# A change to a kernel

A Trainium2 kernel in raw Bass. Each change is traced through the code before it is run; then its result is given, and at the end why.

## The inputs

From the reference program:

~~~python
D_MODEL = 1024
BATCH = 1
SEQ = 256
DEPTH = 2
GRID_W = 64
CTX_LEN = 256
N_MIXERS = 3
EPS = 1e-6
ROPE_BASE = 10000.0
Q_BLOCK = 128
N_MOD = 6
MLA_HEADS = 8
MLA_NOPE = 128
MLA_ROPE = 64
MLA_V = 128
MLA_Q_RANK = 384
MLA_KV_RANK = 256
HG_HEADS = 8
HG_DK = D_MODEL // HG_HEADS
HG_DV = D_MODEL // HG_HEADS
HG_CHUNK = 64
DF_HEADS = 8
DF_DQK = D_MODEL // (2 * DF_HEADS)
DF_DV = 2 * DF_DQK
D_FF = -(-(8 * D_MODEL) // (3 * 256)) * 256
N_MLA = (DEPTH + N_MIXERS - 1) // N_MIXERS
N_HG = (DEPTH + N_MIXERS - 2) // N_MIXERS
N_DF = DEPTH // N_MIXERS
A_HEADS = 8
A_KV_HEADS = 2
A_GROUP = A_HEADS // A_KV_HEADS
A_HEAD_DIM = 64
A_WIDTH = A_HEADS * A_HEAD_DIM
A_KV_WIDTH = A_KV_HEADS * A_HEAD_DIM
A_SCALE = A_HEAD_DIM ** -0.5
ROPE_THETA = 10000.0
ROPE_FREQS = A_HEAD_DIM // 4
B_GROUPS = 4
B_WIDTH = D_MODEL // 2
B_GROUP_DIM = B_WIDTH // B_GROUPS
POOL_WINDOWS = (2, 4, 8, 16)
EVEN_IN = A_WIDTH + 2 * A_KV_WIDTH + B_WIDTH
EVEN_OUT = A_WIDTH + B_WIDTH
C_HEADS = 16
def setup_inputs(seed=0):
    out = dict(first_inputs(seed))
    for name, value in second_inputs(seed + 1).items():
        if name != "x":
            out[name + "_2"] = value
    return out
def setup_inputs(seed=0):
    import zlib
    import numpy as np
    out = dict(_drawn_inputs(seed))
    spreads = {}
    factors = {'norm1_w': 4.713,
     'norm2_w': 5.658,
     'mla_q_norm_w': 8.0,
     'mla_kv_norm_w': 8.0,
     'mla_qn_w': 8.0,
     'mla_qr_w': 8.0,
     'mla_kn_w': 8.0,
     'mla_kr_w': 8.0,
     'hg_o_norm_w': 25.567,
     'a_q_gain_2': 64.0,
     'a_k_gain_2': 63.711,
     'na_rel_bias_2': 27.593,
     'moe_b_group_2': 64.0,
     'moe_b_expert_2': 58.384,
     'ctx_2': 4.573,
     'c_ctx_2': 5.497,
     'ada_b_2': 8.0,
     'norm_mix_g_2': 6.349,
     'norm_ffn_g_2': 8.0,
     'pool_w_2': 4.028,
     'pool_scale_2': 8.0,
     'odd_w_in_2': 3.927,
     'odd_w_out_2': 3.906,
     'moe_w_group_2': 6.681,
     'moe_w_expert_2': 6.608,
     'moe_w1_2': 6.276,
     'moe_w3_2': 5.834,
     'moe_w2_2': 5.814}
    for name, (base, spread) in spreads.items():
        noise = np.random.default_rng([zlib.crc32(name.encode()), seed]).standard_normal(out[name].shape)
        drawn = base * np.exp(spread * noise) if base else spread * noise
        out[name] = jnp.asarray(drawn.astype(out[name].dtype))
    for name, factor in factors.items():
        out[name] = (out[name] * factor).astype(out[name].dtype)
    return out
~~~

## The kernel

This version passes the check below. Parts that the changes do not touch are left out, as marked.

~~~python
import math
from collections import namedtuple
import numpy as np
import concourse.bass as bass
from concourse import mybir
F32 = mybir.dt.float32
I32 = mybir.dt.int32
ALU = mybir.AluOpType
ACT = mybir.ActivationFunctionType
AX = mybir.AxisListType
P = 128
D = 1024
KD = D // P
S = 256
# ... lines 15 to 39 left out
VECS = [("norm1", 2 * KD), ("norm2", 2 * KD), ("mla_q", 3), ("mla_kv", 2), ("mla_qn", 1), ("mla_qr", 1),
        ("mla_kn", 1), ("mla_kr", 1), ("hg_o", 1), ("hg_lb", 4 * KD), ("mix", 2 * KD), ("ffn", 2 * KD),
# ... lines 42 to 75 left out
    where = np.where(q[:, None] < 32, tok[None, :] // GRID, tok[None, :] % GRID).astype(np.float32)
    angle = where * freq[q % 16][:, None]
    cos, sin = np.ones((P, T)), np.zeros((P, T))
    cos[:, :S], sin[:, :S] = np.cos(angle), np.sin(angle)
    put("cos", cos)
    put("sin", sin)
    sign = np.where((np.arange(ROPE) // 16) % 2 == 0, -1.0, 1.0)
    by_row = cos[:ROPE, :S].T.reshape(2, P, ROPE), sin[:ROPE, :S].T.reshape(2, P, ROPE) * sign
    put("cos_rows", by_row[0].transpose(1, 0, 2))
    put("sin_rows", by_row[1].transpose(1, 0, 2))
    masks = np.zeros((2, P, 7, HD))
    q, t = p[:, None] % HD, np.arange(HD)[None, :]
    for l in range(6):
        w = 32 >> l
        same = q // (2 * w) == t // (2 * w)
        masks[0, :, l] = same & ((q // w) % 2 == 0) & ((t // w) % 2 == 1)
        masks[1, :, l] = same & ((q // w) % 2 == 1) & ((t // w) % 2 == 0)
    masks[:, :, 6] = q == t
    put("decay", masks.transpose(1, 0, 2, 3))
    start = np.clip(p % GRID - NA_COLS // 2, 0, GRID - NA_COLS)
    kc = tok % GRID
    inside = (kc[None, :] >= start[:, None]) & (kc[None, :] < start[:, None] + NA_COLS)
    put("near", np.where(inside, 0.0, NEG))
    pools = np.zeros((4, S, S), np.float32)
    for g, w in enumerate(POOLS):
        for t in range(S):
            lo, hi = max(t - w // 2, 0), min(t - w // 2 + w, S)
            pools[g, lo:hi, t] = np.float32(1) / np.float32(hi - lo)
            pools[g, t, t] -= 1
    put("pools", pools.reshape(4, 2, P, S).transpose(2, 0, 1, 3))
    put("slot", np.tile(np.arange(CAP), (P, 1)))
    put("prior", np.tile(np.arange(EPG, 0, -1), (P, 1)))
    put("rounds", np.tile(np.arange(8) * CAP, (P, 1)))
    put("stream", p[:, None] % 32 == np.arange(2)[None, :])
    put("eps", np.full((P, 1), EPS))
    put("token", p[:, None] + P * np.arange(NT)[None, :])
    return c
Boundary = namedtuple("Boundary", "sp pe act dve ready multiplied")
class Signal:
    def __init__(self, nc, name, base=FIRST):
        self.sem = nc.alloc_semaphore(name)
        self.base = base
    def at(self, n):
        return n + self.base
    def passed(self, n):
        self.base += n
class Chain:
    def __init__(self, eng, signal, turn=0, each=0):
        self.eng, self.counts, self.turn, self.each, self.n = eng, signal, turn, each, 0
    def __call__(self, ins):
        self.n += 1
        ins.then_inc(self.counts.sem, 1)
        self.eng.wait_ge(self.counts.sem, self.counts.at(self.turn * self.each + self.n))
def build(nc, io, out):
    act_, dve_, pe_ = nc.scalar, nc.vector, nc.tensor
    def sb(name, shape, dtype=F32):
        return nc.alloc_sbuf_tensor(name, shape, dtype)
    X = sb("X", [P, KD, T])
    A = sb("A", [P, KD, T])
    RING = sb("RING", [P, SLOTS, SLOT])
    BIG = sb("BIG", [P, FB * T])
    WORK = sb("WORK", [P, KD * T])
    MORE = sb("MORE", [P, KD * T])
    RS = sb("RS", [P, 5, T])
    ROOT, SIL = RS[:, 0:3, :], RS[:, 3:5, :]
    MODS = sb("MODS", [P, 4, 48, 2])
    GAIN = sb("GAIN", [P, 2, KD])
    CST = sb("CST", [P, NCON])
    V = sb("V", [P, NVEC])
    CS = sb("CS", [P, 2, KD, 32])
    SMALL = sb("SMALL", [P, 640])
# ... lines 147 to 153 stand in the diff
    def vec(name, a=0, b=None):
        x, y = VEC[name]
        return V[:, x + a:(y if b is None else x + b)]
    IDENT, ONES, PAIR, TURN, TRI = (con(n) for n in ("ident", "ones", "pair", "turn", "tri"))
    COS, SIN = con("cos"), con("sin")
    signals = {}
    def sig(name):
        if name not in signals:
            signals[name] = Signal(nc, name)
        return signals[name]
# ... lines 164 to 177 stand in the diff
                 "unit_rooted", "unit_normed", "unit_flipped", "unit_copied", "side_made", "mod_added",
                 "bounded", "q_made", "queried", "valued", "scanned", "level_exped", "read_in", "masked", "cross_made",
                 "cross_copied", "row_made", "row_kept", "row_squared", "row_summed", "row_rooted", "row_normed", "row_flipped", "row_copied",
                 "gains_in", "wide_in", "wide_silued", "dotted", "product_made", "out_squared", "out_rooted", "out_normed", "out_flipped", "out_copied",
                 "chunk_in0", "chunk_in1", "chunk_in2", "chunk_in3",
                 "xg_copied", "h_flipped", "h_copied", "y_copied", "weighed"):
        sig(name)
    def tile(s, k, n, at=0):
        return RING[:, s, at:at + k * n].rearrange("p (k n) -> p k n", k=k)
    def passed(**counts):
        for name, n in counts.items():
            signals[name].passed(n)
    def half(w):
        return slice(w * S, (w + 1) * S)
    with nc.Block() as block:
        @block.sync
        def _(sp):
            for s in signals.values():
                sp.sem_inc(s.sem, FIRST)
    def ada_of(layer):
        return io["ada_w"][layer] if layer == 0 else io["ada_rows"][layer - 1]
    def ada_bias(layer, at, n):
        x = VEC["ada_b"][0] + 48 * layer
        return V[:, bass.ds(at + x, n)].unsqueeze(2).broadcast_to([P, n, 2])
    def chunk_products(bank, layer, a, w):
        for k in range(4):
            last = pe_.matmul(PB[32 * k:32 * k + 32, bank, :], CS[:, layer // 2, 4 * a + k, :], w[:, k * T:(k + 1) * T],
                              start=a == 0, stop=a == 1)
        return last
    def chunk_flips(bank, at, row):
        for m in range(4):
            last = pe_.matmul(PB[:, bank, at + 2 * m:at + 2 * m + 2], row[:, m * P:(m + 1) * P], con("stream"),
                              start=True, stop=True)
        return last
    def opening(early):
        def spot(n):
            if n < 5:
                return BIG[:, n * SLOT:(n + 1) * SLOT]
            return MORE[:, (n - 5) * SLOT:(n - 4) * SLOT] if n < 7 else RING[:, 5, :]
        late = CON[LATE][0]
        ROW = RS[:, 1:5, :]
        items = [([X[:, k, :] for k in range(KD)], None, None, PB[:, 0, :], ONES, D, P)]
        with nc.Block() as block:
            @block.sync
            def _(sp):
                sp.dma_start(CS[:].rearrange("p a b c -> p (a b c)"), io["cvec"]).then_inc(sig("cvec_in").sem, 16)
                sp.dma_start(CST[:, 0:late], io["consts"]).then_inc(sig("consts_in").sem, 16)
                for w, name in enumerate(("xT", "ctxT")):
                    sp.dma_start(X[:, :, half(w)], io[name].rearrange("p (k t) -> p k t", k=KD)) \
                        .then_inc(sig("x_in").sem, 16)
                for c in range(4):
                    for a in range(2):
                        sp.dma_start(spot(2 * c + a), ada_of(0)[c, a]).then_inc(sig(f"chunk_in{c}").sem, 16)
                sp.dma_start(V[:], io["vecs"]).then_inc(sig("inputs_in").sem, 16)
                early(sp)
                sp.dma_start(CST[:, late:NCON], io["consts_late"]).then_inc(sig("late_in").sem, 16)
            @block.tensor
            def _(pe):
                pe.wait_ge(sig("consts_in").sem, sig("consts_in").at(16))
                for k in range(KD):
                    if k % 2 == 0:
                        pe.wait_ge(sig("squared").sem, sig("squared").at(k // 2 + 1))
                    else:
                        pe.wait_ge(sig("staged").sem, sig("staged").at(k // 2 + 1))
                    last = pe_.matmul(PB[:, 0, :], ONES, WORK[:, k * T:(k + 1) * T], start=k == 0, stop=k == KD - 1)
                last.then_inc(sig("summed").sem, 1)
                pe.wait_ge(sig("silued").sem, sig("silued").at(1))
                def turn_over(c):
                    pe.wait_ge(sig("drained").sem, sig("drained").at(c + 1))
                    chunk_flips(5, 8 * c, ROW[:, c, :]).then_inc(sig("mod_flipped").sem, 1)
                for c in range(4):
# ... lines 249 to 256 left out
            def _(act):
# ... lines 258 to 264 left out
                for c in range(4):
                    act.wait_ge(sig("chunk_made").sem, sig("chunk_made").at(c + 1))
                    act_.activation(ROW[:, c, :], PB[:, 1 + c, :], ACT.Copy).then_inc(sig("drained").sem, 1)
# ... lines 268 to 273 left out
            def _(dve):
# ... lines 275 to 285 left out
                chain(dve_.tensor_tensor(MODS[:, 0, 0:16, :], PB[:, 5, 0:32].rearrange("p (n w) -> p n w", w=2),
                                         vec("ada_b", 0, 16).unsqueeze(2).broadcast_to([P, 16, 2]), ALU.add))
                for w in range(2):
                    last = dve_.scalar_tensor_tensor(
                        out=GAIN[:, w, :], in0=MODS[:, 0, KD:2 * KD, w], scalar=1.0, in1=vec("norm1", 0, KD),
# ... lines 291 to 298 left out
        passed(cvec_in=16, consts_in=16, x_in=32, inputs_in=16, silued=1, squared=KD // 2, staged=KD // 2, summed=1,
               rooted=1, chunk_made=4, drained=4, mod_flipped=4, dve_step=2, spread=KD, gained=1, normed=1,
# ... lines 301 to 312 left out
    def boundary(product, gain, layer, shift, scale, t, free, rest):
# ... lines 314 to 318 left out
        if product:
            weights, nk, src, gate_layer, gate, tp = product
# ... lines 321 to 324 left out
        def sp_part(sp):
# ... lines 326 to 328 left out
            if product:
# ... lines 330 to 339 left out
        def pe_part(pe):
# ... lines 341 to 347 left out
            def add_squares(k):
                if product or k % 2 == 0:
                    pe.wait_ge(*of("squared", k + 1 if product else k // 2 + 1))
# ... lines 351 to 355 left out
            if product:
# ... lines 357 to 376 left out
        def act_part(act):
            act_.activation(SMALL[:, 639:640], con("eps"), ACT.Sqrt)
            for k in range(0, KD, 1 if product else 2):
                if product:
                    act.wait_ge(*of("added", k + 1))
# ... lines 382 to 390 left out
        def dve_part(dve):
            if not product:
# ... lines 393 to 400 left out
            if product:
                for m in range(KD):
# ... lines 403 to 407 left out
                    last.then_inc(sig("added").sem, 1)
# ... lines 409 to 419 left out
        def multiplied(eng):
            if product:
                eng.wait_ge(*of("product_made", KD))
        for s in range(2 if product else 0):
# ... lines 424 to 426 left out
        passed(product_made=KD if product else 0, added=KD if product else 0, squared=KD if product else KD // 2,
               staged=0 if product else KD // 2, summed=1, rooted=1, gained=1, inverted=1, spread=KD, normed=KD)
# ... lines 429 to 449 left out
    def feed_forward(join, w13, w2, layer, t, context=False, sides=()):
# ... lines 451 to 457 left out
        with nc.Block() as block:
# ... lines 459 to 477 left out
            def _(pe):
                def turn(i, first):
                    for s in range(2):
                        pe.wait_ge(loaded[s].sem, loaded[s].at(16 * (i + 1)))
                        pe.wait_ge(sig("h_made").sem, sig("h_made").at(2 * i + s - 1))
# ... lines 483 to 494 left out
            def _(act):
# ... lines 496 to 499 left out
                with act.Fori(0, turns) as i:
                    for s in range(2):
                        act.wait_ge(used[s].sem, used[s].at(i + 1))
                        act.wait_ge(sig("h_made").sem, sig("h_made").at(2 * i + s - 1))
                        act_.activation(SIL[:, s, 0:t], PB[:, 2 * s, 0:t], ACT.Silu).then_inc(sig("silu_made").sem, 1)
            @block.vector
            def _(dve):
# ... lines 507 to 531 left out
                with dve.Fori(0, turns) as i:
                    for s in range(2):
                        side_dots(shares[s], i + 1)
                        dve.wait_ge(sig("silu_made").sem, sig("silu_made").at(2 * i + s + 1))
                        dve_.tensor_tensor(hidden[:, 2 * i + s, 0:t], PB[:, 2 * s + 1, 0:t], SIL[:, s, 0:t],
                                           ALU.mult).then_inc(sig("h_made").sem, 1)
# ... lines 538 to 545 left out
        passed(silu_made=FB, h_made=FB, inputs_in=16 if context else 0)
# ... lines 547 to 623 left out
    def mla(gate_layer):
# ... lines 625 to 647 left out
        row, qr_row = vec("mla_row"), vec("qr_row")
# ... lines 649 to 660 left out
        with nc.Block() as block:
# ... lines 662 to 680 left out
            def _(pe):
# ... lines 682 to 774 left out
                def side_flips(h):
                    pe.wait_ge(sig("drained").sem, sig("drained").at(h + 1))
# ... lines 777 to 787 left out
            def _(act):
# ... lines 789 to 806 left out
                def unit_out(u):
                    g, t, bank = u // NT, u % NT, 4 * (u % 2)
                    heads = slice(4 * g, 4 * g + 4)
                    for n, (dst, gain) in enumerate(((KNT[:, heads, own_rows(t)], vec("mla_kn")),
                                                     (QNT[:, heads, own_rows(t)], vec("mla_qn")),
# ... lines 812 to 833 left out
                for h in range(HEADS):
# ... lines 835 to 853 left out
                    act_.activation(ROW[:, b, :], PB[:, 7, :], ACT.Copy).then_inc(sig("drained").sem, 1)
# ... lines 855 to 954 left out
        passed(latent_made=NT, latent_squared=NT, latent_rooted=NT, latent_normed=NT, latent_flipped=NT, latent_copied=NT,
               unit_made=4 * units, value_copied=units, unit_squared=units, unit_summed=units, unit_rooted=units,
               unit_normed=2 * units, unit_flipped=3 * units, unit_copied=3 * units, scored=2 * n, peaked=2 * n,
               exped=2 * n, shared=2 * n, flipped=2 * n, turned=2 * n, weighted=n, carried=n, drained=n, mod_flipped=n,
# ... lines 959 to 969 left out
    def even_mixer(join, layer):
# ... lines 971 to 990 left out
        with nc.Block() as block:
# ... lines 992 to 997 left out
            def _(pe):
# ... lines 999 to 1059 left out
                def mix(g):
                    pe.wait_ge(sig("pool_copied").sem, sig("pool_copied").at(g + 1))
                    pe_.matmul(PB[:, 7, :], pool_w[:, g, :], MIX, start=True, stop=True).then_inc(sig("projected").sem, 1)
# ... lines 1063 to 1082 left out
            def _(act):
# ... lines 1084 to 1107 left out
                for h in range(heads):
# ... lines 1109 to 1125 left out
                    if h % 2:
                        g = h // 2
                        act.wait_ge(sig("projected").sem, sig("projected").at(g + 1))
                        act_.activation(OT[:, 4 + g, :], PB[:, 7, :], ACT.Copy, scale=vec("pool", g, g + 1)) \
# ... lines 1130 to 1185 left out
        passed(row_made=3 * NT, row_kept=NT, row_squared=NT, row_summed=NT, row_rooted=NT, row_normed=NT, row_flipped=NT,
               row_copied=NT, gains_in=16, bias_in=16, pooled=4, pool_copied=4, projected=4, mixed=4, scored=2 * n, peaked=2 * n,
# ... lines 1188 to 1305 left out
    def hgrn2(join, layer):
# ... lines 1307 to 1331 left out
        lb = vec("hg_lb")
# ... lines 1333 to 1353 left out
        with nc.Block() as block:
# ... lines 1355 to 1498 left out
            def _(act):
# ... lines 1500 to 1537 left out
                def out(h):
                    act.wait_ge(sig("out_flipped").sem, sig("out_flipped").at(h + 1))
                    act_.activation(OTH[:, h, :], PB[:, 7, S:T], ACT.Copy, scale=vec("hg_o")).then_inc(sig("out_copied").sem, 1)
# ... lines 1541 to 1604 left out
                    dve.wait_ge(sig("valued").sem, sig("valued").at(h + 1))
                    for a in range(2):
                        last = dve_.scalar_tensor_tensor(out=ON[:, a, :], in0=PB[:, 7, a * P:(a + 1) * P], scalar=OROOT[:, a:a + 1],
                                                         in1=SG[:, h % 2, a, :], op0=ALU.mult, op1=ALU.mult)
                    last.then_inc(sig("out_normed").sem, 1)
                def mask(h, d):
                    n = 2 * h + d
                    dve.wait_ge(sig("products").sem, sig("products").at(n + 1))
                    dve.wait_ge(sig("attended").sem, sig("attended").at(n))
                    dve_.tensor_tensor(MP[d][:, :, 0:7 * HD], PB[:, 4:6, 0:7 * HD], masks[:, d, :].unsqueeze(1).broadcast_to([P, 2, 7 * HD]),
                                       ALU.mult).then_inc(sig("masked").sem, 1)
                    dve.wait_ge(sig("masked").sem, sig("masked").at(n + 1))
                    if d == 0:
                        last = dve_.tensor_reduce(MP[1][:, :, 7 * HD:], MP[0].rearrange("p a (l t) -> p a t l", l=7), AX.X, ALU.add)
                    else:
                        for c in range(2):
                            r = slice(c * HD, (c + 1) * HD)
                            last = dve_.tensor_reduce(AT[r, :, r], MP[1][r].rearrange("p a (l t) -> p a t l", l=8), AX.X, ALU.add)
                    last.then_inc(sig("attended").sem, 1)
                for h in range(HEADS):
                    par = h % 2
                    if h:
                        out_norm(h - 1)
                    dve.wait_ge(sig("logged").sem, sig("logged").at(h + 1))
                    for d in range(2):
                        for w in range(2):
                            last = dve_.tensor_tensor_scan(cum(d, 1)[:, w, :], ONES256, LF[:, d, half(w)], 0.0,
                                                           ALU.mult, ALU.add)
                        last.then_inc(sig("scanned").sem, 1)
                    for d in range(2):
                        dve.wait_ge(sig("scanned").sem, sig("scanned").at(2 * h + d + 1))
                        x = cum(d, 1 - d)[:, 0, :]
                        for l in range(LEVELS):
                            w = P >> l
                            mid = x.rearrange("p (b i) -> p b i", i=2 * w)[:, :, w - 1:w].unsqueeze(3) \
                                .broadcast_to([P, P // w, 2, w])
                            last = dve_.tensor_tensor(apart(d, l, w), natural(x, w), mid, ALU.subtract)
                        last.then_inc(sig("levelled").sem, 1)
                    dve.wait_ge(sig("gated").sem, sig("gated").at(h + 1))
                    for d in range(2):
                        dve.wait_ge(sig("exped").sem, sig("exped").at(2 * h + d + 1))
                        if h and d == 0:
                            dve.wait_ge(sig("kx_flipped").sem, sig("kx_flipped").at(h))
                        dve_.tensor_tensor(KX[:, d, :], context_keys(d, par), EX[:, d, 1, :], ALU.mult) \
                            .then_inc(sig("decayed").sem, 1)
                    dve.wait_ge(sig("queried").sem, sig("queried").at(h + 1))
                    for d in range(2):
                        dve_.tensor_tensor(QI[:, d, :], queries(d, par), EX[:, d, 0, :], ALU.mult).then_inc(sig("read_in").sem, 1)
                    for d in range(2):
                        dve.wait_ge(sig("level_exped").sem, sig("level_exped").at(2 * h + d + 1))
                        for l in range(LEVELS):
                            w = P >> l
                            last = dve_.tensor_tensor(natural(QKL[:, d, l, :], w), apart(d, l, w), pairs_of(d, par, w), ALU.mult)
                        last.then_inc(sig("levels_ready").sem, 1)
                    for d in range(2):
                        mask(h, d)
                out_norm(HEADS - 1)
                assert chain.n == HEADS + 1, chain.n
        for s in range(6):
            used[s].passed(HEADS // 2)
            loaded[s].passed(16 * HEADS // 2)
        n = HEADS
        passed(act_step=1, staged=1, bounded=1, forgot=n, gated=n, logged=n, q_made=n, queried=n, valued=n, scanned=2 * n,
               exped=2 * n, levelled=2 * n, level_exped=2 * n, decayed=2 * n, read_in=2 * n, levels_ready=2 * n,
               kx_flipped=n, kx_copied=n, state_made=n, state_copied=n, products=2 * n, masked=2 * n, attended=2 * n,
               cross_made=2 * n, cross_copied=2 * n, summed_up=n, out_squared=n, out_rooted=n, out_normed=n,
               out_flipped=n, out_copied=n, dve_step=n + 1)
        return io["hg_w_o"], KD, lambda i: OTH[:, i, :], layer, 2, S
    ROUTER = SIL[:].rearrange("p a b -> p (a b)")[:, 0:KD * NR]
    def experts_early(moe):
        def early(sp):
            sp.dma_start(ROUTER, io["router"][moe]).then_inc(sig("bias_in").sem, 16)
# ... lines 1677 to 1682 stand in the diff
            nonlocal o
            o += n
            assert o <= FB * T
            return BIG[:, o - n:o]
        XG = BIG[:, 0:2 * D].rearrange("p (b n) -> p b n", b=2)
        ahead = 3 if by_rows else 2
        XGT = take(2 * D).rearrange("p (b k c) -> p b k c", b=2, k=KD)
        HS = take(2 * DE).rearrange("p (j n) -> p j n", j=2)
        HB = take(8 * CAP).rearrange("p (j k c) -> p j k c", j=2, k=4)
        Y2 = take(2 * D).rearrange("p (b n) -> p b n", b=2)
        SWT = take(T)
        SEL = WORK[:, 0:NT * P].rearrange("p (a c) -> p a c", a=NT)
        SELW = WORK[:, NT * P:2 * NT * P].rearrange("p (a c) -> p a c", a=NT)
        W36 = ROUTER.rearrange("p (k n) -> p k n", n=NR)
        free = [2 * NT * P]
        def small(*shape):
            n = int(np.prod(shape))
            a = WORK[:, free[0]:free[0] + n]
            free[0] += n
            if len(shape) == 2:
                return a.rearrange("p (a b) -> p a b", a=shape[0])
            if len(shape) == 3:
                return a.rearrange("p (a b c) -> p a b c", a=shape[0], b=shape[1])
            return a
        LG, GS, G1, GW = small(nt, NR), small(nt, NG), small(nt, NG), small(nt, 1)
        M1, M2, E2 = small(nt, 1), small(nt, 1), small(nt, 1)
        PI, LE, LE2, O1, O2 = small(nt, EPG), small(nt, EPG), small(nt, EPG), small(nt, EPG), small(nt, EPG)
        WIDE, MEM, WT, RK = small(nt, NG, EPG), small(nt, NG, EPG), small(nt, NG, EPG), small(nt, NE + 8)
        CNT, NRF = small(1), small(8)
        EXPO = small(nt, NG)
        router_steps = 34
        weights = io["moe_w"][moe]
        WTF = WT.rearrange("p a g e -> p a (g e)")
        pairs = NE // 2
        turns = pairs // 2
        laps = 4 * PARTS // SPOTS
        def wide(x, shape, axis):
            return x.unsqueeze(axis).broadcast_to([P] + shape)
        def across(x, n):
            return x.broadcast_to([P, nt, n])
        def spot(e, part):
            return (PARTS * e + part) % SPOTS, (PARTS * e + part) // SPOTS
        def spot_tile(s, k, n):
            flat = RING[:, s, :] if s < SLOTS else MORE[:, (s - SLOTS) * SLOT:(s - SLOTS + 1) * SLOT]
            return flat.rearrange("p (k n) -> p k n", k=k)
        def slots_of(j):
            return slice(j * CAP, (j + 1) * CAP)
        with nc.Block() as block:
            def rounds(eng):
                eng.wait_ge(sig("rounds_in").sem, sig("rounds_in").at(1))
                return eng.value_load(ROUNDS[0:1, 0:1], min_val=1, max_val=t // CAP)
            @block.gpsimd
            def _(pool):
                join.multiplied(pool)
                nc.gpsimd.memset(Y2[:, 1, :], 0.0).then_inc(sig("cleared").sem, 1)
                nc.gpsimd.memset(SWT, 0.0).then_inc(sig("cleared").sem, 1)
                if by_rows:
                    def fetch(g, b):
                        pool.wait_ge(sig("indexed").sem, sig("indexed").at(g + 1))
                        pool.sem_inc(sig("index_seen").sem, 1)
                        nc.gpsimd.indirect_dma_start(XG[:, b, :], None, token_rows,
                                                     bass.IndirectOffsetOnAxis(INDEX[b][:], 0)).then_inc(rows_in[b].sem, 16)
                    pool.wait_ge(sig("rows_kept").sem, sig("rows_kept").at(16 * nt))
                    fetch(0, 0)
                    fetch(1, 1)
                    every = rounds(pool)
                    with pool.Fori(0, every) as r, pool.Fori(0, turns) as i:
                        for b in range(2):
                            fetch(2 * (turns * r + i) + b + 2, b)
            @block.sync
            def _(sp):
# ... lines 1754 to 1758 left out
                every = sp.alloc_register(f"every{moe}")
                sp.reg_mov(every, 1)
                with sp.Fori(0, every) as r:
# ... lines 1762 to 1768 left out
                    sp.wait_ge(sig("rounds_in").sem, sig("rounds_in").at(1))
                    sp.reg_load(every, ROUNDS[0:1, 0:1])
            @block.tensor
            def _(pe):
# ... lines 1773 to 1780 left out
                last.then_inc(sig("projected").sem, 1)
# ... lines 1782 to 1797 left out
                def gather(g, c, b, use):
                    if by_rows:
                        pe.wait_ge(rows_in[b].sem, rows_in[b].at(16 * (use + 1)))
# ... lines 1801 to 1809 left out
                def indices(g):
                    pe.wait_ge(sig("picked").sem, sig("picked").at(g + 1))
                    pe.wait_ge(sig("indexed").sem, sig("indexed").at(g))
                    pe.wait_ge(sig("pick_copied").sem, sig("pick_copied").at(g - 2))
# ... lines 1814 to 1847 left out
                def scatter(g, b, c):
                    pe.wait_ge(sig("y_copied").sem, sig("y_copied").at(2 * g))
                    pe.wait_ge(sig("pick_copied").sem, sig("pick_copied").at(g))
                    for m in range(4 * c, 4 * c + 4):
                        pe.wait_ge(sig("added").sem, sig("added").at(KD * g + m - 1))
                        pe_.matmul(PB[:, 6 + m % 2, 0:t], Y2[:, b, m * P:(m + 1) * P], SWT[:, 0:t], start=True, stop=True) \
                            .then_inc(sig("scattered").sem, 1)
# ... lines 1855 to 1862 left out
                with pe.Fori(0, every) as r, pe.Fori(0, turns) as i:
                    turn = turns * r + i
                    for b in range(2):
# ... lines 1866 to 1882 left out
                        last.then_inc(sig("pick_flipped").sem, 1)
# ... lines 1884 to 1887 left out
            def _(act):
# ... lines 1889 to 1919 left out
                with act.Fori(0, every) as r, act.Fori(0, turns) as i:
                    turn = turns * r + i
                    for b in range(2):
# ... lines 1923 to 1930 left out
                        act.wait_ge(sig("pick_flipped").sem, sig("pick_flipped").at(g + 1))
                        act_.activation(SWT[:, 0:t], PB[:, 3, 0:t], ACT.Copy).then_inc(sig("pick_copied").sem, 1)
                        y_out(turn, b, 2 * b + 1)
            @block.vector
            def _(dve):
                join.dve(dve)
                c = Chain(dve, sig("dve_step"))
                dve.wait_ge(sig("projected").sem, sig("projected").at(1))
                bias = vec("moe_b", moe * NR, (moe + 1) * NR).unsqueeze(1).broadcast_to([P, nt, NR])
# ... lines 1940 to 1979 left out
                dve_.tensor_copy(ROUNDS[:], CNT[0:1]).then_inc(sig("rounds_in").sem, 1)
# ... lines 1981 to 1992 left out
                def index(g, b, use):
                    dve.wait_ge(sig("indices_made").sem, sig("indices_made").at(g + 1))
                    dve.wait_ge(rows_in[b].sem, rows_in[b].at(16 * use))
# ... lines 1996 to 2002 left out
                def add(g, k):
                    for m in range(4 * k, 4 * k + 4):
                        dve.wait_ge(sig("scattered").sem, sig("scattered").at(KD * g + m + 1))
                        for w in range(streams):
                            last = dve_.scalar_tensor_tensor(
                                out=X[:, m, half(w)], in0=PB[:, 6 + m % 2, half(w)], scalar=piece(2 + moe, 5, m, w),
                                in1=X[:, m, half(w)], op0=ALU.mult, op1=ALU.add)
                        last.then_inc(sig("added").sem, 1)
# ... lines 2011 to 2020 left out
                with dve.Fori(0, every) as r:
                    with dve.Fori(0, turns) as i:
                        for b in range(2):
# ... lines 2024 to 2029 left out
                            dve.wait_ge(sig("pick_flipped").sem, sig("pick_flipped").at(g))
# ... lines 2031 to 2039 left out
                                dve.wait_ge(sig("gathered").sem, sig("gathered").at(2 * g + 4))
                            pick(p + ahead)
                    dve.wait_ge(sig("picked").sem, sig("picked").at(pairs * r + pairs + ahead))
                    dve.wait_ge(sig("weighed").sem, sig("weighed").at(pairs * r + pairs))
                    dve_.tensor_scalar(RK, RK, -float(CAP), None, ALU.add).then_inc(sig("rank_in").sem, 1)
                    dve.wait_ge(sig("rank_in").sem, sig("rank_in").at(r + 2))
                for k in range(2):
                    add(every * pairs, k)
        passed(bias_in=16, projected=1, token_flipped=nt, token_copied=nt, routed=1, ranked=1, peaked=1,
               group_exped=1, second_in=1, second_exped=1, dve_step=router_steps, rounds_in=1, cleared=2,
               rows_kept=16 * nt if by_rows else 0)
        counted = used + loaded + [sig(n) for n in ("picked", "gathered", "indices_made", "indexed", "index_seen", "xg_copied",
                                                    "expert_silu", "expert_h", "h_flipped", "h_copied", "y_copied",
                                                    "weighed", "pick_flipped", "pick_copied", "scattered", "added",
                                                    "rank_in")]
        with nc.Block() as block:
            @block.sync
            def _(sp):
                for s in counted:
                    sp.sem_clear(s.sem)
                    sp.sem_inc(s.sem, FIRST)
        for s in counted:
            s.base = FIRST
    def final_norm():
        with nc.Block() as block:
            @block.sync
            def _(sp):
                for k in range(0, KD, 2):
                    sp.wait_ge(sig("spread").sem, sig("spread").at(k + 2))
                    sp.dma_start(out.rearrange("(k p) t -> p k t", p=P)[:, k:k + 2], A[:, k:k + 2, 0:S]) \
                        .then_inc(sig("stored").sem, 16)
                sp.wait_ge(sig("stored").sem, sig("stored").at(16 * KD // 2))
            @block.scalar
            def _(act):
                act_.activation(SMALL[:, 639:640], con("eps"), ACT.Sqrt)
                for k in range(0, KD, 2):
                    act_.activation(WORK[:, k * T:k * T + S], X[:, k, 0:S], ACT.Square).then_inc(sig("squared").sem, 1)
                act.wait_ge(sig("summed").sem, sig("summed").at(1))
                act_.activation(ROOT[:, 0, 0:S], PB[:, 0, 0:S], ACT.Sqrt, bias=con("eps"), scale=1.0 / D) \
                    .then_inc(sig("rooted").sem, 1)
            @block.tensor
            def _(pe):
                for k in range(KD):
                    if k % 2 == 0:
                        pe.wait_ge(sig("squared").sem, sig("squared").at(k // 2 + 1))
                    else:
                        pe.wait_ge(sig("staged").sem, sig("staged").at(k // 2 + 1))
                    last = pe_.matmul(PB[:, 0, 0:S], ONES, WORK[:, k * T:k * T + S], start=k == 0, stop=k == KD - 1)
                last.then_inc(sig("summed").sem, 1)
            @block.vector
            def _(dve):
                for k in range(1, KD, 2):
                    dve_.tensor_tensor(WORK[:, k * T:k * T + S], X[:, k, 0:S], X[:, k, 0:S], ALU.mult) \
                        .then_inc(sig("staged").sem, 1)
                dve.wait_ge(sig("rooted").sem, sig("rooted").at(1))
                dve_.reciprocal(ROOT[:, 0, 0:S], ROOT[:, 0, 0:S]).then_inc(sig("inverted").sem, 1)
                dve.wait_ge(sig("inverted").sem, sig("inverted").at(1))
                for k in range(KD):
                    dve_.scalar_tensor_tensor(out=A[:, k, 0:S], in0=X[:, k, 0:S], scalar=vec("final", k, k + 1),
                                              in1=ROOT[:, 0, 0:S], op0=ALU.mult, op1=ALU.mult).then_inc(sig("spread").sem, 1)
        passed(squared=KD // 2, staged=KD // 2, summed=1, rooted=1, inverted=1, spread=KD, stored=16 * KD // 2)
    def nothing(sp):
        pass
    w13, w2 = io["ffn_w13"], io["ffn_w2"]
    opening(mla_early)
    product = mla(0)
    product = feed_forward(boundary(product, vec("norm2", 0, KD), 0, 3, 4, T, feed_free((1, 2)), feed_rest(w13[0], (1, 2))),
                           w13[0], w2[0], 0, T, sides=(1, 2))
    product = hgrn2(boundary(product, vec("norm1", KD, 2 * KD), 1, 0, 1, T, hgrn2_head(1), hgrn2_head(0)), 1)
    product = feed_forward(boundary(product, vec("norm2", KD, 2 * KD), 1, 3, 4, S, feed_free((3,)),
                                    feed_rest(w13[1], (3,), True)), w13[1], w2[1], 1, S, True, sides=(3,))
# ... lines 2111 to 2117 stand in the diff
    for m, name in enumerate(("moe_w1_2", "moe_w3_2")):
        cut = i[name].reshape(2, NE, 2, 4, P, DE).transpose(0, 1, 2, 4, 3, 5)
        w[:, :, m:4:2] = cut.reshape(2, NE, 2, P, SLOT)
    cut = i["moe_w2_2"].reshape(2, NE, 2, 2, P, D).transpose(0, 1, 2, 4, 3, 5)
    w[:, :, 4:6] = cut.reshape(2, NE, 2, P, SLOT)
    return w
def layouts(i):
    def blocks(a):
        return np.ascontiguousarray(a.reshape(-1, P).T)
    def rows(a):
        return a.reshape(-1, P, a.shape[1]).transpose(1, 0, 2).reshape(P, -1)
    def strips(a, n):
        return np.stack([rows(a[:, c:c + n]) for c in range(0, a.shape[1], n)])
    def row_pairs(a):
        return np.stack([rows(a[c:c + 2 * P]) for c in range(0, a.shape[0], 2 * P)])
    def modulators(a):
        return np.stack([[[rows(w[h * DE:(h + 1) * DE, c:c + T]) for h in range(2)] for c in range(0, 6 * D, T)]
                         for w in a])
    def twice(a):
        return np.ascontiguousarray(np.tile(a.reshape(-1, HD), (1, 2)).T)
    def everywhere(a):
        return np.ascontiguousarray(np.tile(a.reshape(1, -1), (P, 1)))
    vecs = {
        "norm1": blocks(i["norm1_w"]), "norm2": blocks(i["norm2_w"]), "mla_q": blocks(i["mla_q_norm_w"]),
        "mla_kv": blocks(i["mla_kv_norm_w"]), "mla_qn": blocks(i["mla_qn_w"]), "mla_qr": twice(i["mla_qr_w"]),
        "mla_kn": blocks(i["mla_kn_w"]), "mla_kr": twice(i["mla_kr_w"]), "hg_o": blocks(i["hg_o_norm_w"]),
        "hg_lb": blocks(i["hg_lb_logits"]), "mix": blocks(i["norm_mix_g_2"]), "ffn": blocks(i["norm_ffn_g_2"]),
        "a_q": twice(i["a_q_gain_2"]), "a_k": twice(i["a_k_gain_2"]), "pool": blocks(i["pool_scale_2"]),
        "final": blocks(i["final_g_2"]), "ada_b": np.concatenate([blocks(i["ada_b"]), blocks(i["ada_b_2"])], axis=1),
        "mla_row": everywhere(np.concatenate([i["mla_q_norm_w"], i["mla_kv_norm_w"], i["mla_kr_w"]], axis=1)),
        "qr_row": everywhere(i["mla_qr_w"]),
        "moe_b": everywhere(np.concatenate([i["moe_b_group_2"], i["moe_b_expert_2"]], axis=1)),
    }
    pair = [np.stack([i["c"][0], i["c_ctx"]]), np.stack([i["c_2"][0], i["c_ctx_2"]])]
    padded = np.concatenate([np.stack(pair), np.zeros((2, 30, D), np.float32)], axis=1)
    tok = np.arange(S)
    row = tok[None, :] // GRID - tok[:, None] // GRID + NA_ROWS - 1
    col = np.clip(tok[None, :] % GRID - tok[:, None] % GRID + NA_COLS - 1, 0, 2 * NA_COLS - 2)
    bias = i["na_rel_bias_2"][0][:, row, col]
    given = {
        "xT": rows(i["x"][0].T), "ctxT": rows(i["ctx"][0].T), "ctxT_2": rows(i["ctx_2"][0].T),
        "vecs": np.concatenate([vecs[n] for n, _ in VECS], axis=1),
        "cvec": padded.reshape(2, 32, KD, P).transpose(3, 0, 2, 1).reshape(P, -1),
        "router": np.concatenate([i["moe_w_group_2"], i["moe_w_expert_2"]], axis=2)
        .reshape(2, KD, P, NR).transpose(0, 2, 1, 3).reshape(2, P, KD * NR),
        "moe_w": experts_laid_out(i),
        "bias": bias.reshape(KD, 4, P, S).transpose(0, 2, 1, 3).reshape(KD, P, 4 * S),
        "consts": constants()[:, :CON[LATE][0]], "consts_late": constants()[:, CON[LATE][0]:],
    }
    given["ada_w"] = modulators(i["ada_w"][0:1])
    given["ada_rows"] = np.stack([w.T.reshape(12, 2, 2, P, D).transpose(0, 1, 3, 2, 4).reshape(12, 2, P, 2 * D)
                                  for w in (i["ada_w"][1], i["ada_w_2"][0], i["ada_w_2"][1])])
    given["cwide"] = np.stack([everywhere(np.stack(x)) for x in pair])
    given["ffn_w13"] = np.stack([np.concatenate([strips(w1, P), strips(w3, P)], axis=2)
                                 for w1, w3 in zip(i["ffn_w1"], i["ffn_w3"])])
    given["ffn_w2"] = np.stack([row_pairs(w) for w in i["ffn_w2"]])
    for n in ("mla_w_o", "hg_w_o", "even_w_out_2", "odd_w_out_2"):
        given[n] = row_pairs(i[n][0])
    given["mla_w_in"] = rows(i["mla_w_in"][0])
    uq, ukv = i["mla_w_uq"][0].reshape(QR, HEADS, P + ROPE), i["mla_w_ukv"][0].reshape(KVR, HEADS, 2 * P)
    given["mla_w_heads"] = np.stack([np.concatenate([rows(w.reshape(w.shape[0], -1)) for w in (
        ukv[:, 4 * g:4 * g + 4, P:], ukv[:, 4 * g:4 * g + 4, :P], uq[:, 4 * g:4 * g + 4, :P], uq[:, 4 * g:4 * g + 4, P:])],
        axis=1) for g in range(2)])
    hg = i["hg_w_in"][0].reshape(D, 5, HEADS, P)
    given["hg_w_in"] = np.stack([np.concatenate([rows(hg[:, j, h].reshape(D, -1)) for j in (1, 2, 0, [3, 4])], axis=1)
                                 for h in range(HEADS)])
    swap = np.arange(HD).reshape(2, 2, 16)[:, ::-1].reshape(-1)
    gains = [i["a_q_gain_2"][0]] * 8 + [i["a_k_gain_2"][0]] * 2
    given["even_rows"] = everywhere(np.concatenate(gains + [g[swap] for g in gains]))
    given["even_w_in_2"] = strips(i["even_w_in_2"][0], S)
    given["odd_w_in_2"] = strips(i["odd_w_in_2"][0], P).reshape(3, KD, P, D).transpose(1, 2, 0, 3).reshape(KD, P, 3 * D)
# ... lines 2189 to 2201 left out
~~~

## The check

Each version is built for the chip and then run in the instruction-level simulator with its race detector on. The run must end, and the outputs must be finite and agree with the reference within bounds. A version can fail by a data race, a semaphore race, a deadlock, NaN or inf, wrong values, a read of memory that it has not written, or a refusal by the build. The simulator fills memory that was never written with NaN and refuses most reads of bytes that still belong to an earlier tile. The race detector takes semaphore waits and drains, with what follows from them, as order. Queue order serves between TensorE's matmuls and transposes, except in the row-tile case below; on another engine it does not order a compute instruction's write after an earlier compute instruction's read, whatever the distance. It also counts as data races, when nothing orders them, two engines on one PSUM bank and 32-partition quadrant, reads included; two matmuls from different row tiles of one tiling mode into one bank and quadrant; and two Pool instructions in which different Q7 cores both read or both write the same 16 partitions, the cores being counted from each operand's start partition. A wait on an engine's compute instruction covers its earlier compute instructions. Most reads of SBUF or PSUM bytes last written under another tensor's name are refused, padding included.

## Change 1, to the kernel above

~~~diff
--- before.py
+++ after.py
@@ -147,7 +147,7 @@
     ROUNDS = sb("ROUNDS", [1, 1], I32)
     INDEX = [sb(f"INDEX{b}", [P, 1], I32) for b in range(2)]
     token_rows = nc.dram_tensor("token_rows", (T, D), F32).ap()
-    rows_in = [Signal(nc, f"rows_in{b}", 0) for b in range(2)]
+    rows_of = [Signal(nc, f"rows_in{b}", 0) for b in range(4)]
     PB = nc.alloc_psum_tensor("PB", [P, 8, T], F32)
     def con(name):
         return CST[:, CON[name][0]:CON[name][1]]
@@ -164,14 +164,14 @@
     loaded = [sig(f"loaded{s}") for s in range(SPOTS)]
     used = [sig(f"used{s}") for s in range(SPOTS)]
     for name in ("inputs_in", "stored", "dve_step", "act_step", "squared", "summed", "rooted", "normed",
-                 "rotated", "roped", "mod_summed", "silu_made", "h_made", "drained", "projected",
+                 "silu_made", "h_made", "drained", "projected",
                  "scored", "peaked", "exped", "shared", "flipped", "turned", "weighted", "carried",
                  "staged", "gated", "forgot", "logged", "summed_up", "decayed", "spread", "levelled",
                  "levels_ready", "kx_flipped", "kx_copied", "state_made", "state_copied", "products",
                  "attended", "read_out", "biased", "bias_in", "pooled", "pool_copied", "mixed",
                  "token_flipped", "token_copied", "routed", "group_exped", "second_exped", "ranked",
                  "rank_in", "picked", "gathered", "indices_made", "indexed", "rows_kept", "index_seen", "expert_silu", "expert_h",
-                 "slots_out", "pick_flipped", "pick_copied", "scattered", "added", "rounds_in",
+                 "pick_flipped", "pick_copied", "scattered", "added", "rounds_in",
                  "cleared", "absed", "mod_flipped", "inverted", "second_in", "cvec_in", "consts_in", "x_in", "late_in",
                  "silued", "chunk_made", "gained", "latent_made", "latent_squared", "latent_rooted", "latent_normed",
                  "latent_flipped", "latent_copied", "unit_made", "value_copied", "unit_squared", "unit_summed",
@@ -1677,6 +1677,7 @@
         return early
     def experts(join, layer, moe, t, by_rows):
         nt, streams = t // P, t // S
+        rows_in = rows_of[2 * moe:2 * moe + 2]
         ATK = BIG[:, 0:NT * D].rearrange("p (a n) -> p a n", a=NT)
         o = NT * D
         def take(n):
@@ -2111,7 +2112,7 @@
     product = even_mixer(boundary(product, vec("mix", 0, KD), 2, 0, 1, T, even_free, even_rest), 2)
     experts(boundary(product, vec("ffn", 0, KD), 2, 3, 4, T, nothing, experts_early(0)), 2, 0, T, True)
     product = odd_mixer(boundary(None, vec("mix", KD, 2 * KD), 3, 0, 1, T, nothing, odd_early), 3)
-    experts(boundary(product, vec("ffn", KD, 2 * KD), 3, 3, 4, S, nothing, experts_early(1)), 3, 1, S, False)
+    experts(boundary(product, vec("ffn", KD, 2 * KD), 3, 3, 4, S, nothing, experts_early(1)), 3, 1, S, True)
     final_norm()
 def experts_laid_out(i):
     w = np.empty((2, NE, PARTS, P, SLOT), np.float32)
~~~

### Trace

1. The diff, hunk by hunk.
 - The list `rows_in` of two signals becomes `rows_of`, four signals with base 0 named `rows_in0` to `rows_in3`.
 - Four names leave the signal list: `rotated`, `roped`, `mod_summed`, `slots_out`.
 - Inside `experts`, `rows_in = rows_of[2 * moe:2 * moe + 2]`.
 - The last `experts` call (layer 3, `moe` 1, `t` = S = 256) passes `by_rows=True`. This adds Pool fetches, `token_rows` DRAM, `INDEX`, `rows_kept`, `indexed` and `index_seen`, and sets `ahead` to 3 instead of 2.

2. Do the removed names still have users? No printed wait, increment or `passed(...)` call names any of the four. `sig` would create a missing name late, without its `sem_inc(s.sem, FIRST)`, but no printed line asks for one. Some bodies are left out and cannot be checked. The semaphore total falls by four and rises by two, so the semaphore limit is no nearer.

3. Are the new signals consistent? `moe` 0 takes indices 0 and 1, and `moe` 1 takes 2 and 3. They are not in `signals`, so they get no FIRST increment, and their base is 0. In `index(g, b, use)`, `rows_in[b].at(16 * use)` with use 0 waits for 0 and passes at once. The gather waits for 16 at use 0, for 32 at use 1, and so on. Fetches 0 and 2 on b = 0 bring 16, then 32. One shared pair would have begun `moe` 1 at a count that depends on the run-time `every`, and neither the `counted` list nor `passed` touches it. The separate pair starts `moe` 1 at a true zero.

4. Trips of the Pool loop for `moe` 1. First, `fetch(0, 0)` and `fetch(1, 1)` wait for `indexed.at(1)` and `at(2)`. At r = 0, i = 0 it fetches 2 and 3. A middle trip i fetches 2i+2 and 2i+3. The last trip fetches pairs*every and pairs*every+1. Does DVE make that many indices? Its formulas depend on `pairs`, `ahead` and `r`, not on `t`; the printed wait `picked.at(pairs * r + pairs + ahead)` allows three picks beyond the end, and the last fetch needs two. The exact `index` calls are left out, but no printed count ties them to nt = 4. The bound of `every` is `t // CAP`, computed from this call's `t`.

5. `rows_kept`: `moe` 0 passes 16*4 = 64 and the base advances by 64. `moe` 1 waits for `at(16 * nt)`, 32 beyond that, and `passed` adds 32. The storing lines are left out. The wait and the `passed` expression both use this call's `nt`.

6. XG is `BIG[:, 0:2 * D]`, the same bytes as ATK blocks 0 and 1, and with nt = 2 those are all the live ATK blocks. Can fetch 0 overwrite ATK before it reaches DRAM? Pool waits on `rows_kept` for all 32 before either fetch, and the Trainium skill's DMA page says a full increment means the data has landed. The overlap is covered for both blocks.

7. Can `moe` 1's store into `token_rows` meet a read still in flight from `moe` 0? The last `moe` 0 fetch (b = 1) writes `XG[:, 1, :]`, that is `BIG[:, D:2D]`, and reads `token_rows` and `INDEX[1]`. The printed code shows no wait for that particular completion. The version before already wrote ATK block 1 on those bytes in `moe` 1, so an unordered fetch would have been a write race there. The DMA's one completion covers its reads as well, and the new stores of ATK follow that ATK write. For the first `INDEX[1]` write, the blocks in between give the same separation, as far as the printed lines show.

8. Are the fetched values right? The stores fill rows 0 to 255, and rows 256 to 511 keep `moe` 0 data. `token` is p + 128a, at most 255 for a below 2. An empty slot's selection column is zero, so its index is 0, a written row, and its zero weight adds nothing. No index leaves the 512 rows. The index matmul's loop bound is left out.

9. Do counters cleared after `moe` 0 fit? `indexed`, `index_seen`, `indices_made`, `picked` and `gathered` are all in `counted`, set to FIRST with base FIRST. ROUNDS gains a Pool reader, which waits for `rounds_in.at(1)`. The offsets `at(g)` and `at(g - 2)` start from FIRST again. PSUM use in the row path was laid out for t = T, and at S the flip target `PB[:, 3, 0:t]` only shrinks.

10. Weighing: no fault is found. The riskiest new access is `moe` 1's fetch into XG over ATK together with the second use of `token_rows`. The first is closed by `pool.wait_ge(sig("rows_kept").sem, sig("rows_kept").at(16 * nt))`, and the counts by `rows_of[2 * moe:2 * moe + 2]`. What risk remains is in the left-out index and store lines, where a data race would be the likeliest form. The forecast is a pass.

Verdict before the run: it passes the check (chance of passing: 82 in 100).

### Result

The version passed the check. It also gave the right result on a Trainium2 chip.

## Why change 1 passed

A near version failed with a data race:

~~~text
RaceCondition: Single-core race (core 0)
READ(BIG) without proper synchronization with prior op WRITE(BIG) that updates rows_in0 to 160, but this READ only waited on rows_in0 >= 144. The prior op is SDMA packets on SWDGE queue 0 (qPoolDynamic) engines 0,1,2,3,4,5,6,7,8,9,10,11,12,13,14,15 (#18 on engine 0).
Prior Instruction I-8886 :  PL DMACopy out=[dt.float32@BIG_set:[[11264, 128], [1, 1024]]] in=[dt.float32@token_rows_set:[[1024, 512], [1, 1024]], dt.int32@INDEX0_set:[[1, 128], [1, 1]], R[Pool_last_index_8884]] queue=qPoolDynamic mode=Copy oob_is_err=True cce_op=AluOpType.bypass single_packet=False ant_dge_precooked=False  update:S[rows_in0]+=16
[cut]
~~~

From that version to this one:

~~~diff
--- before.py
+++ after.py
@@ -148,5 +148,5 @@
     INDEX = [sb(f"INDEX{b}", [P, 1], I32) for b in range(2)]
     token_rows = nc.dram_tensor("token_rows", (T, D), F32).ap()
-    rows_in = [Signal(nc, f"rows_in{b}", 0) for b in range(2)]
+    rows_of = [Signal(nc, f"rows_in{b}", 0) for b in range(4)]
     PB = nc.alloc_psum_tensor("PB", [P, 8, T], F32)
     def con(name):
@@ -165,5 +165,5 @@
     used = [sig(f"used{s}") for s in range(SPOTS)]
     for name in ("inputs_in", "stored", "dve_step", "act_step", "squared", "summed", "rooted", "normed",
-                 "rotated", "roped", "mod_summed", "silu_made", "h_made", "drained", "projected",
+                 "silu_made", "h_made", "drained", "projected",
                  "scored", "peaked", "exped", "shared", "flipped", "turned", "weighted", "carried",
                  "staged", "gated", "forgot", "logged", "summed_up", "decayed", "spread", "levelled",
@@ -172,5 +172,5 @@
                  "token_flipped", "token_copied", "routed", "group_exped", "second_exped", "ranked",
                  "rank_in", "picked", "gathered", "indices_made", "indexed", "rows_kept", "index_seen", "expert_silu", "expert_h",
-                 "slots_out", "pick_flipped", "pick_copied", "scattered", "added", "rounds_in",
+                 "pick_flipped", "pick_copied", "scattered", "added", "rounds_in",
                  "cleared", "absed", "mod_flipped", "inverted", "second_in", "cvec_in", "consts_in", "x_in", "late_in",
                  "silued", "chunk_made", "gained", "latent_made", "latent_squared", "latent_rooted", "latent_normed",
@@ -1678,4 +1678,5 @@
     def experts(join, layer, moe, t, by_rows):
         nt, streams = t // P, t // S
+        rows_in = rows_of[2 * moe:2 * moe + 2]
         ATK = BIG[:, 0:NT * D].rearrange("p (a n) -> p a n", a=NT)
         o = NT * D
~~~

The easiest place to break was the completion count of the row fetches, because this change makes the second `experts` call fetch rows too. `gather` waits for `rows_in[b].at(16 * (use + 1))`. The signals have base 0, and neither `passed(...)` nor the `counted` reset touches them.

The near version kept one pair for both calls. Its message shows the failure: a read of `BIG` had waited only for `rows_in0 >= 144`, while the Pool DMA into the 1024 floats at the start of `BIG` (`XG[:, 0, :]`) raises it to 160. Likely the first call left the count at 144, nine fetches of 16. The second call's low targets were then already met, so its first new fetch, the tenth, was not waited for. The message does not name the reader; the transposes in `gather` are likely.

Here `rows_of` holds four signals and `rows_in = rows_of[2 * moe:2 * moe + 2]` gives each call its own pair. The second call starts at zero, so 16 means its own fetch 0 has landed. The deciding rule is the DMA page's: a wait on a DMA's semaphore shows that its data has landed only if it counts the full increment of that DMA. The message applies it. The write into XG over ATK is held by the `rows_kept` wait for 16 * 2 = 32.

The trace in hindsight. Step 3 decided it: it named the stale count of a shared pair and the slice that removes it, which is the near version's fault. Step 7 rests on left-out ATK writes and store lines and argues partly from the version before; step 8's zero selection column and zero weight are also not printed, nor are the `index` calls of step 4. The pass settles these for the checker on the tested inputs. The correct chip result was reported separately. Runs with `every` at another value are not run as far as shown.

To carry over. When a block that counts DMA completions from a fixed base of 0 is used a second time, check that its semaphore really starts at that base: own semaphores, a reset, or an advanced base.
